# A change to a kernel

A Trainium2 kernel in raw Bass. Each change is traced through the code before it is run; then its result is given, and at the end why.

## The inputs

From the reference program:

~~~python
D_MODEL = 2048
BATCH = 1
SEQ = 256
DEPTH = 1
MEM_LEN = 256
CHUNK = 64
EPS = 1e-6
GLA_HEADS = 4
GLA_DK = D_MODEL // 16
GLA_DV = D_MODEL // 8
GLA_QK = GLA_HEADS * GLA_DK
GLA_V = GLA_HEADS * GLA_DV
GLA_RANK = 16
GLA_TAU = 16.0
GDN_HEADS = 8
GDN_DK = D_MODEL // 16
GDN_DV = D_MODEL // 16
GDN_QK = GDN_HEADS * GDN_DK
GDN_V = GDN_HEADS * GDN_DV
CONV_W = 4
XA_HEADS = 4
XA_DH = D_MODEL // 8
XA_W = XA_HEADS * XA_DH
N_BRANCH = 3
D_FF = ((8 * D_MODEL // 3 + 255) // 256) * 256
IN_SIZES = (GLA_QK, GLA_QK, GLA_V, GLA_RANK, GLA_V,
            2 * GDN_QK + GDN_V, GDN_HEADS, GDN_HEADS, GDN_V,
            XA_W, N_BRANCH * D_MODEL)
W_IN_COLS = sum(IN_SIZES)
kernel_name = "hybrid_gla_gdn_memxattn_macaron"
_drawn_inputs = setup_inputs
def setup_inputs(seed: int = 0) -> dict:
    key = jax.random.key(seed)
    ks = iter(list(jax.random.split(key, 40)))
    L = DEPTH
    def dense(shape, fan_in):
        return jax.random.normal(next(ks), shape, jnp.float32) * (fan_in ** -0.5)
    def gain(n):
        return 1.0 + 0.02 * jax.random.normal(next(ks), (L, n), jnp.float32)
    x = jax.random.normal(next(ks), (BATCH, SEQ, D_MODEL), jnp.float32)
    mem = jax.random.normal(next(ks), (BATCH, MEM_LEN, D_MODEL), jnp.float32)
    dt = jnp.exp(jax.random.uniform(next(ks), (L, GDN_HEADS), jnp.float32,
                                    jnp.log(1e-3), jnp.log(1e-1)))
    gdn_dt_bias = dt + jnp.log(-jnp.expm1(-dt))
    gdn_a_log = jnp.log(jax.random.uniform(next(ks), (L, GDN_HEADS), jnp.float32, 1.0, 16.0))
    return {
        "x": x,
        "mem": mem,
        "n_ffn1_pre": gain(D_MODEL),
        "w_ffn1_gu": dense((L, D_MODEL, 2 * D_FF), D_MODEL),
        "w_ffn1_down": dense((L, D_FF, D_MODEL), D_FF),
        "n_ffn1_post": gain(D_MODEL),
        "n_mix_pre": gain(D_MODEL),
        "w_in": dense((L, D_MODEL, W_IN_COLS), D_MODEL),
        "gla_w_lr2": dense((L, GLA_RANK, GLA_QK), GLA_RANK),
        "gla_b_lr": 0.1 * jax.random.normal(next(ks), (L, GLA_QK), jnp.float32),
        "gla_norm": gain(GLA_DV),
        "gdn_conv": dense((L, CONV_W, 2 * GDN_QK + GDN_V), CONV_W),
        "gdn_a_log": gdn_a_log,
        "gdn_dt_bias": gdn_dt_bias,
        "gdn_norm": gain(GDN_DV),
        "mem_norm": gain(D_MODEL),
        "w_mem_kv": dense((L, D_MODEL, 2 * XA_W), D_MODEL),
        "w_up_gla": dense((L, GLA_V, D_MODEL), GLA_V),
        "w_up_gdn": dense((L, GDN_V, D_MODEL), GDN_V),
        "w_up_xa": dense((L, XA_W, D_MODEL), XA_W),
        "w_out": dense((L, D_MODEL, D_MODEL), D_MODEL),
        "n_mix_post": gain(D_MODEL),
        "n_ffn2_pre": gain(D_MODEL),
        "w_ffn2_gu": dense((L, D_MODEL, 2 * D_FF), D_MODEL),
        "w_ffn2_down": dense((L, D_FF, D_MODEL), D_FF),
        "n_ffn2_post": gain(D_MODEL),
    }
def setup_inputs(seed=0):
    import zlib
    import numpy as np
    out = dict(_drawn_inputs(seed))
    spreads = {}
    factors = {'n_ffn1_pre': 2.868,
     'n_ffn1_post': 4.085,
     'gla_norm': 132.684,
     'gdn_norm': 132.445,
     'mem_norm': 29.717,
     'n_mix_post': 3.944,
     'n_ffn2_pre': 18.825,
     'n_ffn2_post': 93.76,
     'gla_b_lr': 2.807}
    for name, (base, spread) in spreads.items():
        noise = np.random.default_rng([zlib.crc32(name.encode()), seed]).standard_normal(out[name].shape)
        drawn = base * np.exp(spread * noise) if base else spread * noise
        out[name] = __import__('jax').numpy.asarray(drawn.astype(out[name].dtype))
    for name, factor in factors.items():
        out[name] = (out[name] * factor).astype(out[name].dtype)
    return out
~~~

## The kernel

This version passes the check below. Parts that the changes do not touch are left out, as marked.

~~~python
import math
import concourse.bass as bass
from concourse import mybir
from contextlib import ExitStack
D = 2048
SEQ = 256
P = 128
NT = SEQ // P
D_FF = ((8 * D // 3 + 255) // 256) * 256
CW = 512
UK = 2
RING = 4
# ... lines 13 to 40 left out
U_D, U_F, U_O = KT_D // UK, KT_F // UK, KT_O // UK
N_GU = D_FF // CW
# ... lines 43 to 48 left out
UB, QB = {}, {}
_u = _q = 0
for _name, _n in PHASES:
    UB[_name], QB[_name] = _u, _q
# ... lines 53 to 73 left out
SEVEN_AT = (2, 4, 6)
N7 = len(SEVEN_AT)
DOWN_AT = (4, 7, 10, 13, 16, 19)
D7 = len(DOWN_AT)
SIDES_AHEAD = 3
LAST_ORDER = (0, 1, 4, 2, 7, 3, 10, 5, 13, 6, 16, 8, 19, 9, 11, 12, 14, 15, 17, 18, 20, 21)
LAST_PAIRS = 14
LAST_AT = tuple(LAST_ORDER.index(k) for k in DOWN_AT)
# ... lines 82 to 91 left out
def hybrid_layer(nc, a, out, h_dram, mk_dram, mv_dram):
# ... lines 93 to 99 left out
    with ExitStack() as ctx:
        def sb(name, shape, dt=fp32):
            return ctx.enter_context(nc.sbuf_tensor(name, shape, dt))
        def overlay(*groups):
            made = {}
            most, size = 0, {fp32: 4, f32r: 4, mybir.dt.bfloat16: 2}
            for group in groups:
                total = 0
# ... lines 108 to 118 left out
        def sem(name):
            if name not in sems:
                sems[name] = ctx.enter_context(nc.semaphore(name))
            return sems[name]
# ... lines 123 to 171 left out
        down_hi, down_lo, down_a, down_side = (ov[k] for k in ("down_hi", "down_lo", "down_a", "down_side"))
# ... lines 173 to 189 left out
        wsum, wsum_hi, wsum_lo = ov["wsum"], ov["wsum_hi"], ov["wsum_lo"]
# ... lines 191 to 193 left out
        TOP, BOTTOM = slice(0, P), slice(P, 2 * P)
# ... lines 195 to 275 left out
        acc = ctx.enter_context(nc.psum_tensor("acc", [P, 2, NT, CW], fp32))
        mix = ctx.enter_context(nc.psum_tensor("mix", [P, 4, CW], fp32))
# ... lines 278 to 292 left out
        hi_ready, lo_ready, unit_used = sem("hi_ready"), sem("lo_ready"), sem("unit_used")
# ... lines 294 to 304 left out
        def sevens(f, i, s, per, j):
            if isinstance(i, int) and i > N_GU:
                return (f * ((N_GU - 1) * N7 + D7) + (N_GU - 1) * N7 + D7 * (i - N_GU) + s) * per + j
            return at((f * ((N_GU - 1) * N7 + D7) - N7) * per, i, N7 * per, s * per + j)
# ... lines 309 to 337 left out
        def _(sp):
            def load(n, j, pieces):
                s = j % RAW
                if not isinstance(n, int) or n >= RAW:
                    sp.wait_ge(unit_used, n - RAW + 1)
# ... lines 343 to 437 left out
        def _(pl):
# ... lines 439 to 464 left out
            for l in range(7):
                m = 1 << l
                nb = P // (2 * m)
                for h in range(2):
                    part = lev[:, l, :].rearrange("p (b h m) -> p b h m", h=2, m=m)[:, :, h, :]
                    first = (1 - h) * m
                    const(pl.memset(part, 1.0))
                    select(part, ALU.is_ge, 0.0, -first, [[-2 * m, nb], [0, m]], 1)
                    select(part, ALU.is_ge, 0.0, first + m - 1, [[2 * m, nb], [0, m]], -1)
# ... lines 474 to 485 left out
            def rsqrt(k, half=False, t=None):
                n = norm_at(k, t)
                ts = slice(0, NT) if t is None else slice(t, t + 1)
# ... lines 489 to 496 left out
            def fetch(c):
                if c == 0:
                    pl.wait_ge(unit_used, UB["mem"])
# ... lines 500 to 504 left out
                pl.dma_start(block_post[b][:, :], post.broadcast_to([P, D])).then_inc(sem("post_in"), 16)
# ... lines 506 to 508 left out
                pl.wait_ge(sem("rows_turned"), r + 1)
                if before:
                    pl.wait_ge(sem("rows_lo"), before)
                swap_quarters(dst, src, rows_swapped(r)[0])
            rsqrt(R_X)
            pl.engine_nop().then_inc(sem("act_lo"), 1)
# ... lines 515 to 521 stand in the diff
                    pl.wait_ge(sem("squared"), 8 * R_MEM + 2 * (c - 1))
                pl.dma_start(res[:, c % 2], mem_v[:, :, c * CW:(c + 1) * CW]).then_inc(sem(f"res_in{c % 2}"), 16)
            swap_rows(R_MEMORY + 2, swapped, turned, 2)
            swap_rows(R_MEMORY + 3, swapped, turned, 3)
            rsqrt(R_MEM)
            fetch(0)
# ... lines 528 to 534 left out
            pl.wait_ge(unit_used, UB["mem"])
# ... lines 536 to 552 left out
            pl.wait_ge(unit_used, UB["proj"])
# ... lines 554 to 558 left out
            for g in range(NG):
# ... lines 560 to 592 left out
                for i in range(BLOCK - 1):
# ... lines 594 to 597 left out
                    pl.tensor_tensor(xcol[:, :, i + 1:], xcol[:, :, i + 1:], term[:, :, i + 1:], ALU.subtract).then_inc(sem("substituted"), 1)
# ... lines 599 to 601 left out
            pl.wait_ge(unit_used, UB["up1"])
            fetch_block(1, a["n_mix_post"])
            swap_rows(R_MIXED + 2, m_swapped, m_turned, R_MIXED + 2)
            rsqrt(R_OUT, t=0)
            rsqrt(R_OUT, t=1)
            for c in range(4):
                store_h(1, c)
# ... lines 609 to 615 stand in the diff
        @block.tensor
        def _(pe):
            def unit(n, j, hi, lo, k0, par, first, last, before):
                s, l = j % RING, j % RAW
                pe.wait_ge(lo_ready, n + 1)
                if first and (not isinstance(before, int) or before > 0):
                    pe.wait_ge(acc_out[par], before)
                for k in range(UK):
                    for t in range(NT):
                        cols = slice(t * P, (t + 1) * P)
                        for m, (x, w) in enumerate(((hi, whi[:, s]), (hi, wlo[:, l]), (lo, whi[:, s]))):
                            ins = nc.tensor.matmul(acc[:, par, t, :], x[:, k0 + k, cols], w[:, k, :],
                                                   start=first and k == 0 and m == 0,
                                                   stop=last and k == UK - 1 and m == 2)
                ins.then_inc(unit_used, 1)
            def chunk(n0, j0, count, hi, lo, par, before, between=None, skip=0, skew=0):
                for j in range(skip, count - skew):
                    unit(n0 + j, j0 + j, hi, lo, UK * j, par, j == 0, j == count - 1, before)
                    if between is not None:
                        between(j0 + j)
            def front(f, q):
                n0, tq = UB[f"gu{f + 1}"], (T_X, T_H2)[f]
                if f == 1:
                    pe.wait_ge(acc_out[0], q)
                for t in range(NT):
                    for j in range(SKEW):
                        if t == 0:
                            pe.wait_ge(lo_ready, n0 + j + 1)
# ... lines 644 to 646 left out
                        for k in range(UK):
                            for m, (x, w) in enumerate(((x_hi, whi), (x_hi, wlo), (x_lo, whi))):
                                ins = nc.tensor.matmul(acc[:, 0, t, :], x[:, UK * j + k, t * P:(t + 1) * P], w[:, j, k, :],
                                                       start=j == 0 and k == 0 and m == 0, stop=False)
                        if t == 1:
                            ins.then_inc(unit_used, 1)
# ... lines 653 to 656 left out
            def back(n0, j0, count, hi, lo, par, after=None):
                for t in range(NT):
                    for j in range(count - SKEW, count):
                        if t == 0:
                            pe.wait_ge(lo_ready, n0 + j + 1)
                        for k in range(UK):
                            for m, (x, w) in enumerate(((hi, whi[:, (j0 + j) % RING]), (hi, wlo[:, (j0 + j) % RAW]),
                                                        (lo, whi[:, (j0 + j) % RING]))):
                                ins = nc.tensor.matmul(acc[:, par, t, :], x[:, UK * j + k, t * P:(t + 1) * P],
                                                       w[:, k, :], start=False,
                                                       stop=j == count - 1 and k == UK - 1 and m == 2)
                        if t == 1:
                            ins.then_inc(unit_used, 1)
                            if after is not None:
# ... lines 671 to 681 left out
            def gu(f, i, first):
                base, q = UB[f"gu{f + 1}"], QB[f"gu{f + 1}"] // 2
                def between(j):
                    if first and j < U_D - 1:
                        pe.wait_ge(t_lo, half_tiles((T_X, T_H2)[f]) + j + 2)
                    if first and f == 0 and j == U_D:
# ... lines 688 to 691 left out
                if first:
                    front(f, q)
                    pe.wait_ge(t_lo, half_tiles((T_X, T_H2)[f]) + SKEW + 1)
                for half in range(2):
                    chunk(at(base, i, 2 * U_D, half * U_D), half * U_D, U_D, x_hi, x_lo, half, q + i, between,
                          skip=SKEW if first and half == 0 else 0)
            def products(bank, sides, weights, start, stop):
                for m, (a, b) in enumerate(((0, 0), (0, 1), (1, 0))):
                    ins = nc.tensor.matmul(bank, sides[a], weights[b], start=start and m == 0, stop=stop and m == 2)
                return ins
            def pair_stage(f, i, count, n_of, x_hi, x_lo, seven_at, side_of, order=None, r0=0, ends=True):
# ... lines 703 to 705 left out
                kp = lambda q: q if order is None else order[q]
                w = lambda j, k: (whi[:, (r0 + j) % RING, k, :], wlo[:, (r0 + j) % RAW, k, :])
                def eight(q):
                    for c in range(2):
                        j = 2 * q + c
                        pe.wait_ge(lo_ready, n_of(j) + 1)
                        if i is N_GU and q == U_F - 2 and c == 0:
                            pe.wait_ge(sem("act_lo"), (f + 1) * N_GU + 1)
                        for t in range(NT):
                            if q == 0:
                                pe.wait_ge(*freed[c, t])
                            for k in range(UK):
                                rows, cols = UK * kp(q) + k, slice(t * P, (t + 1) * P)
                                ins = products(acc[:, c, t, :], (x_hi[:, rows, cols], x_lo[:, rows, cols]), w(j, k),
                                               q == 0 and k == 0, ends and q == count - 1 and k == UK - 1)
                            if ends and q == count - 1 and t == 0:
                                ins.then_inc(sem("row_done"), 1)
                        ins.then_inc(unit_used, 1)
                def seven(q, s):
                    g, u = 2 * q, 2 * q + 1
# ... lines 726 to 741 stand in the diff
                    else:
                        eight(q)
# ... lines 744 to 750 stand in the diff
                    return side_tile(s, m)
                if f == 0:
                    pe.wait_ge(sem("vecT_ready"), 3)
                pair_stage(f, i, QUADS, lambda j: at(base, i, 2 * U_D, j), x_hi, x_lo, SEVEN_AT, side_of)
# ... lines 755 to 761 stand in the diff
                    kp, c = last_unit(j)
                    r = 2 * U_F + j
                    if 0 in ts:
                        pe.wait_ge(lo_ready, base + r + 1)
                    for t in ts:
                        for k in range(UK):
                            rows, cols = UK * kp + k, slice(t * P, (t + 1) * P)
                            ins = products(acc[:, c, t, :], (act_hi[:, rows, cols], act_lo[:, rows, cols]),
# ... lines 770 to 772 left out
                if f and second:
                    pair_stage(f, N_GU + 1, LAST_PAIRS, lambda j: base + 2 * U_F + j, act_hi, act_lo, LAST_AT, side_of,
                               LAST_ORDER, 2 * U_F, False)
                    for j in range(2 * LAST_PAIRS, 2 * U_F - SKEW):
                        rest(j, (0, 1)).then_inc(unit_used, 1)
# ... lines 778 to 780 left out
                    for j in range(2 * U_F - SKEW, 2 * U_F):
                        rest(j, (1,)).then_inc(unit_used, 1)
                    return
                pe.wait_ge(sem("act_lo"), (f + 1) * N_GU)
                pair_stage(f, N_GU, U_F, lambda j: base + j, act_hi, act_lo, DOWN_AT, side_of)
# ... lines 786 to 853 left out
            def mixer_steps(slot, g):
                j = STEP_AT[slot]
                if j is None:
                    return
                qp = QB["proj"] // 2
                need = lambda name, n=None: pe.wait_ge(*(in_group(name, g) if n is None else (sem(name), n)))
# ... lines 860 to 1058 left out
        def _(ac):
            act = nc.scalar.activation
            def split(n, per_i, j):
                i, n0, per = per_i
                if isinstance(n, int):
                    l, loads = (n + LOOK) % RAW, (n + LOOK) // RAW + 1
                else:
                    l, loads = (n0 + j + LOOK) % RAW, i * (per // RAW) + ((n0 + j + LOOK) // RAW + 1)
                ac.wait_ge(raw_full[l], loads * LOADED)
                ac.wait_ge(unit_used, n + 1)
                act(whi[:, l % RING], raw[:, l], ACT.Copy).then_inc(hi_ready, 1)
            def slots(n0, i, per, tasks, until=None):
                for j in range(per):
                    if until is None or j + LOOK < until:
                        split(at(n0, i, per, j), (i, n0, per), j)
# ... lines 1074 to 1080 left out
            def square_rows(n, b, t):
# ... lines 1082 to 1084 left out
                else:
                    ac.wait_ge(unit_used, n + 1)
                ac.wait_ge(sem("squared"), 8 * k + 6 + t)
                act(junk[:, :], acc[:, 1, t, :], ACT.Square, accum_out=ssp[:, k, t, 3:4]).then_inc(sem("squared"), 1)
            def square_product(n, par, b, c):
                k = (None, R_OUT, R_D2)[b]
                ac.wait_ge(unit_used, n + 1)
                for t in range(NT):
# ... lines 1093 to 1095 left out
                    act(junk[:, :], acc[:, par, t, :], ACT.Square, accum_out=ssp[:, k, t, c:c + 1]).then_inc(sem("squared"), 1)
# ... lines 1097 to 1107 left out
            def upper(tq, dst, pair, gain=None, scale=1.0):
                v = mix[:, 2 * pair:2 * pair + 2, :].rearrange("p b (k s) -> p (b k) s", s=SEQ)
                ac.wait_ge(t_done, tq + 1)
                if gain is None:
# ... lines 1112 to 1126 left out
            def take_out(n, par, dst, k):
                ac.wait_ge(unit_used, n + 1)
                for t in range(NT):
                    ins = act(dst[:, t, :], acc[:, par, t, :], ACT.Copy, scale=rs[:, k, t:t + 1])
                ins.then_inc(acc_out[par], 1)
            def gu(f, i, first):
                n0, q = UB[f"gu{f + 1}"], QB[f"gu{f + 1}"] // 2
                def tasks(j):
                    if first and j in (1, 3):
                        first_upper(f, 2 + j // 2)
                    if first and 3 <= j < 7:
                        c = j - 3
                        squares((R_X, R_H2)[f], c, nat[:, :, c * CW:(c + 1) * CW])
                    if first and f == 0 and j == U_D:
# ... lines 1141 to 1145 left out
                    if j == U_D - 1:
# ... lines 1147 to 1150 left out
                        ac.wait_ge(unit_used, at(n0, i, 2 * U_D, j) + 1)
                        for t in range(NT):
                            act(gate_t(t), acc[:, 0, t, :], ACT.Silu,
                                scale=rs[:, (R_X, R_H2)[f], t:t + 1]).then_inc((sem("gate_row"), acc_out[0])[t], 1)
                    if j == 14:
                        ac.wait_ge(unit_used, at(n0, i, 2 * U_D, j) + 1)
                        ac.wait_ge(sem("side"), 5 * (D7 + 1) * f + 5)
                        act(seven_rows(x_hi)[:, :, 0, BOTTOM], side[:, :, 3, :], ACT.Copy)
                        for hi, lo, v in side_parts():
                            ins = act(hi, v, ACT.Copy)
                        ins.then_inc(sem("side_hi"), 1)
                slots(n0, i, 2 * U_D, tasks)
# ... lines 1163 to 1174 stand in the diff
                    ac.wait_ge(sem("product"), at(f * N_GU, i, 1, 0))
                act(gate_t(0, h), mix[:, 0, :], ACT.Copy).then_inc(sem("first_copied"), 1)
            def quads(f, i):
                n0, q = UB[f"gu{f + 1}"], QB[f"gu{f + 1}"] // 2
                def silu(t):
                    act(gate_t(t), gate_t(t), ACT.Silu, scale=rs[:, (R_X, R_H2)[f], t:t + 1]).then_inc(sem("gated"), 1)
                for j in range(2 * U_D):
                    split_pairs(f, i, SEVEN_AT, at(n0, i, 2 * U_D, j), (i, n0, 2 * U_D), j)
                    if j == UPPER_AT:
                        upper_act(f * N_GU - 1 + i, act_hi[:, ds(i * 4 - 4, 4), :])
                    if j == 2 * SEVEN_AT[-1]:
                        copy_first(f, i, at(n0, i, 2 * U_D, j))
# ... lines 1187 to 1193 left out
            def down(f):
                n0, q = UB[f"down{f + 1}"], QB[f"down{f + 1}"] // 2
                def tasks(j):
# ... lines 1197 to 1213 left out
                    if f == 1 and i == 1 and j == 2 * LAST_AT[-1]:
                        copy_first(f, N_GU + 1, n0 + 2 * U_F + j, 1)
# ... lines 1216 to 1230 left out
                for j in range(2 * U_F):
                    split_pairs(f, N_GU, DOWN_AT, n0 + j, (0, n0, 2 * U_F), j)
                    tasks(j)
                    if j % 2 == 0 and j // 2 + SIDES_AHEAD in DOWN_AT:
                        e = DOWN_AT.index(j // 2 + SIDES_AHEAD)
                        ac.wait_ge(sem("side"), 5 * (D7 + 1) * f + 5 * (e + 2))
                        act(down_hi[:, e], down_side[:, e % 2], ACT.Copy).then_inc(sem("down_hi"), 1)
                    if j == 2 * DOWN_AT[-1]:
                        copy_first(f, N_GU, n0 + j)
                i = 1
                if f == 0:
                    slots(n0, i, 2 * U_F, tasks)
                    return
                for j in range(2 * U_F):
                    if j + LOOK < 2 * U_F:
                        split_pairs(f, N_GU + 1, LAST_AT, n0 + 2 * U_F + j, (0, n0, 2 * U_F), j)
                    tasks(j)
            def memory():
                def tasks(j):
                    if j in (3, 5, 7, 9):
                        c = (j - 3) // 2
                        ac.wait_ge(unit_used, UB["mem"])
# ... lines 1253 to 1299 left out
            def mixer_steps(slot, g):
# ... lines 1301 to 1303 left out
                need = lambda name, n=None: ac.wait_ge(*(in_group(name, g) if n is None else (sem(name), n)))
# ... lines 1305 to 1517 left out
        def _(ve):
            tt, stt, ts = nc.vector.tensor_tensor, nc.vector.scalar_tensor_tensor, nc.vector.tensor_scalar
            def split(n, j):
                l = (n + LOOK) % RAW if isinstance(n, int) else (j + LOOK) % RAW
                ve.wait_ge(hi_ready, n + LOOK + 1)
                tt(wlo[:, l], raw[:, l], whi[:, l % RING].bitcast(fp32), ALU.subtract).then_inc(lo_ready, 1)
# ... lines 1524 to 1528 left out
            def lower(tq, dst, dst_hi, pair, gain=None, scale=None):
                v = mix[:, 2 * pair:2 * pair + 2, :].rearrange("p b (k s) -> p (b k) s", s=SEQ)
                hi = dst_hi.bitcast(fp32)
                if gain is not None:
                    for half in range(2):
                        ve.wait_ge(t_hi, half_tiles(tq) + half + 1)
                        for blk in (2 * half, 2 * half + 1):
                            ins = stt(dst[:, blk, :], v[:, blk, :], vecT[:, gain + blk:gain + blk + 1], hi[:, blk, :],
                                      ALU.mult, ALU.subtract)
# ... lines 1538 to 1540 left out
                if scale is not None:
                    ins = stt(dst, v, scale, hi, ALU.mult, ALU.subtract)
                else:
                    ins = tt(dst, v, hi, ALU.subtract)
# ... lines 1545 to 1548 left out
            def lower_rows(f, c, t):
                v = mix[:, 2 * c:2 * c + 2, :].rearrange("p b (k s) -> p (b k) s", s=SEQ)
                rows, gain = slice(t * P, (t + 1) * P), (0, 3 * KT_D)[f] + 4 * c
                for half in range(2):
# ... lines 1553 to 1556 left out
                    for blk in (2 * half, 2 * half + 1):
                        ins = stt(x_lo[:, 4 * c + blk, rows], v[:, blk, rows], vecT[:, gain + blk:gain + blk + 1],
                                  x_hi[:, 4 * c + blk, rows].bitcast(fp32), ALU.mult, ALU.subtract)
                    ins.then_inc(sem("first_lo") if t == 0 else t_lo, 1)
            def norm_sum(k, t=None):
                ts = slice(0, NT) if t is None else slice(t, t + 1)
                ve.wait_ge(sem("squared"), 8 * k + 8 - (t == 0))
                nc.vector.tensor_reduce(ssum[:, k, ts], ssp[:, k, ts], AXX, ALU.add).then_inc(sem("norm_sum"), 1)
            def residual_rows(b, t, c):
# ... lines 1566 to 1570 left out
                src = wsum[:, t, :] if (b, c) == (2, 3) else nat[:, t, cs]
# ... lines 1572 to 1583 left out
            def gu(f, i, first):
                n0, q = UB[f"gu{f + 1}"], QB[f"gu{f + 1}"] // 2
                k = (R_X, R_H2)[f]
                def tasks(j):
                    if first and j == 1:
                        first_lower(f, 2)
                    if first and j == 4:
                        first_lower(f, 3)
                    if first and j == 6:
# ... lines 1593 to 1595 left out
                    if j == 15:
                        ve.wait_ge(sem("side_hi"), f + 1)
                        tt(seven_rows(x_lo)[:, :, 0, BOTTOM], side[:, :, 3, :],
                           seven_rows(x_hi)[:, :, 0, BOTTOM].bitcast(fp32), ALU.subtract)
                        for hi, lo, v in side_parts():
                            ins = tt(lo, v, hi.bitcast(fp32), ALU.subtract)
                        ins.then_inc(sem("side_lo"), 1)
                    if j == 2 * U_D - 1:
                        ve.wait_ge(sem("norm_rs"), norm_at(k))
                        ve.wait_ge(unit_used, at(n0, i, 2 * U_D, j) + 1)
                        ve.wait_ge(acc_out[0], q + i + 1)
                        for t in range(NT):
                            stt(up_t(t), acc[:, 1, t, :], rs[:, k, t:t + 1], gate_t(t), ALU.mult,
# ... lines 1609 to 1611 left out
                slots(n0, i, 2 * U_D, tasks)
            def sides(f):
                xh, xl = seven_rows(x_hi).bitcast(fp32), seven_rows(x_lo).bitcast(fp32)
                a11, a12, a21, a22 = (a_sum[:, :, k, cols] for cols in (TOP, BOTTOM) for k in range(UK))
                step = lambda n: ve.wait_ge(sem("side"), 5 * (D7 + 1) * f + n)
# ... lines 1617 to 1622 left out
                tt(side[:, :, 3, :], a21, a22, ALU.subtract).then_inc(sem("side"), 1)
                tt(side[:, :, 1, :], a21, a11, ALU.subtract).then_inc(sem("side"), 1)
                step(2)
                tt(side[:, :, 0, :], a11, side[:, :, 3, :], ALU.subtract).then_inc(sem("side"), 1)
                step(4)
                tt(side[:, :, 2, :], a12, side[:, :, 0, :], ALU.subtract).then_inc(sem("side"), 1)
            def weight_sums(f, i, s, j, loads):
# ... lines 1630 to 1632 left out
                if s:
                    ve.wait_ge(sem("sum_used"), sevens(f, i, s, 1, 0))
                tt(wsum[:, 0, :], raw[:, g, 0, :], raw[:, u, 0, :], ALU.add).then_inc(sem("sums"), 1)
                ve.wait_ge(sem("sums"), sevens(f, i, s, 4, 1))
                tt(wsum[:, 1, :], wsum[:, 0, :], raw[:, u, 1, :], ALU.add).then_inc(sem("sums"), 1)
                tt(raw[:, u, 0, :], raw[:, u, 0, :], raw[:, u, 1, :], ALU.add).then_inc(sem("sums"), 1)
                ve.wait_ge(sem("sums"), sevens(f, i, s, 4, 2))
                tt(wsum[:, 2, :], wsum[:, 1, :], raw[:, g, 1, :], ALU.add).then_inc(sem("sums"), 1)
                ve.wait_ge(sem("sums"), sevens(f, i, s, 4, 4))
            def split_pair(n, j):
                g = (j + LOOK) % RAW - 1
                ve.wait_ge(hi_ready, n + LOOK + 1)
                tt(wlo[:, g:g + 2], raw[:, g:g + 2], whi[:, g % RING:g % RING + 2].bitcast(fp32),
                   ALU.subtract).then_inc(lo_ready, 2)
            def split_pairs(f, i, seven_at, n, j, loads, at_j=None):
                q = ((j if at_j is None else at_j) + LOOK) // 2
# ... lines 1649 to 1663 stand in the diff
                tt(gate_t(1, h), mix[:, 3, :], up_t(0, h), ALU.add).then_inc(sem("combined"), 1)
# ... lines 1665 to 1671 stand in the diff
                    ve.wait_ge(sem("combined"), per_chunk(f, i, 4, 2))
                    tt(up_t(1), mix[:, 1, :], gate_t(1), ALU.add).then_inc(sem("combined"), 1)
                    ve.wait_ge(unit_used, n + 1)
                    ve.wait_ge(sem("combined"), per_chunk(f, i, 4, 3))
                    tt(gate_t(1), acc[:, 0, 1, :], gate_t(1), ALU.subtract).then_inc(acc_out[0], 1)
                if j == 2 * count - 1:
# ... lines 1678 to 1680 left out
                    tt(up_t(0), acc[:, 1, 0, :], up_t(0), ALU.add).then_inc(sem("up_row"), 1)
                    ve.wait_ge(unit_used, n + 1)
                    tt(up_t(1), acc[:, 1, 1, :], up_t(1), ALU.add).then_inc(acc_out[1], 1)
            def quads(f, i):
                n0, q = UB[f"gu{f + 1}"], QB[f"gu{f + 1}"] // 2
                k = (R_X, R_H2)[f]
                def tasks(j):
# ... lines 1688 to 1692 left out
                    combine(f, i, lambda j: at(n0, i, 2 * U_D, j), QUADS, SEVEN_AT[-1], j)
                for j in range(2 * U_D):
                    tasks(j)
                    split_pairs(f, i, SEVEN_AT, at(n0, i, 2 * U_D, j), j, i * (2 * U_D // RAW) + ((n0 + j + LOOK) // RAW + 1))
# ... lines 1697 to 1701 left out
            def take_rows(n, b, t):
# ... lines 1703 to 1705 left out
                else:
                    ve.wait_ge(unit_used, n + 1)
                ve.wait_ge(sem("squared"), 8 * k + 6 + t + 1)
                tt(nat[:, t, cs], acc[:, 1, t, :], block_post[b][:, cs], ALU.mult).then_inc(sem("taken"), 1)
# ... lines 1710 to 1720 left out
            def lower_act(n, dst, hi):
                ve.wait_ge(sem("act_hi"), n + 1)
                v = lambda t: t.rearrange("p k (t q l) -> p (k t) q l", t=NT, l=32)
                tt(v(dst), swapped.rearrange("p (q b l) -> p b q l", q=4, l=32), v(hi).bitcast(fp32),
                   ALU.subtract).then_inc(sem("act_lo"), 1)
# ... lines 1726 to 1730 left out
            def lower_turned(dst, hi, src, gain, done):
                for k in range(4):
                    for t in range(NT):
                        scale = 0.5 if gain is None else vecT[:, gain + k:gain + k + 1]
                        ins = stt(by_token(dst)[:, k, t], by_block(src)[:, k, t], scale, by_token(hi)[:, k, t].bitcast(fp32),
                                  ALU.mult, ALU.subtract)
                ins.then_inc(done, 1)
            def take_product(n, par, b, c):
                ve.wait_ge(unit_used, n + 1)
                cs = slice(c * CW, (c + 1) * CW)
                if b == 0:
                    nc.vector.tensor_copy(nat[:, :, cs], acc[:, par]).then_inc(acc_out[par], 1)
                    return
                if c == 0:
                    ve.wait_ge(sem("post_in"), 16 * b)
                tt(nat[:, 1, cs], acc[:, par, 1, :], block_post[b][:, cs], ALU.mult).then_inc(sem("taken"), 1)
                ve.wait_ge(sem("squared"), 8 * (None, R_OUT, R_D2)[b] + 2 * c + 1)
                tt(nat[:, 0, cs], acc[:, par, 0, :], block_post[b][:, cs], ALU.mult).then_inc(sem("taken"), 1)
# ... lines 1749 to 1751 left out
            def down_sides(f, e):
                k, h = UK * DOWN_AT[e], e % 2
                a, side = down_a[:, h], down_side[:, h]
                step = lambda n: ve.wait_ge(sem("side"), 5 * (D7 + 1) * f + 5 * (e + 1) + n)
                if e == 0:
                    ve.wait_ge(unit_used, UB[f"down{f + 1}"])
                tt(a, act_hi[:, k:k + UK, :].bitcast(fp32), act_lo[:, k:k + UK, :].bitcast(fp32), ALU.add).then_inc(sem("side"), 1)
                step(1)
                tt(side[:, 3], a[:, 0, BOTTOM], a[:, 1, BOTTOM], ALU.subtract).then_inc(sem("side"), 1)
                tt(side[:, 1], a[:, 0, BOTTOM], a[:, 0, TOP], ALU.subtract).then_inc(sem("side"), 1)
                step(2)
                tt(side[:, 0], a[:, 0, TOP], side[:, 3], ALU.subtract).then_inc(sem("side"), 1)
                step(4)
                tt(side[:, 2], a[:, 1, TOP], side[:, 0], ALU.subtract).then_inc(sem("side"), 1)
            def down_sides_lower(f, e):
                ve.wait_ge(sem("down_hi"), f * D7 + e + 1)
                tt(down_lo[:, e], down_side[:, e % 2], down_hi[:, e].bitcast(fp32), ALU.subtract).then_inc(sem("down_lo"), 1)
            def scale_product(c):
                cs = slice(c * CW, (c + 1) * CW)
                if c == 0:
                    ve.wait_ge(sem("post_in"), 32)
                for t in range(NT):
                    ve.wait_ge(sem("squared"), 8 * R_D2 + 2 * c + t + 1)
                    tt(nat[:, t, cs], nat[:, t, cs], block_post[2][:, cs], ALU.mult).then_inc(sem("taken"), 1)
# ... lines 1776 to 1782 stand in the diff
                    tt(up_t(0, 1), mix[:, 1, :], up_t(0, 1), ALU.add).then_inc(sem("combined"), 1)
                if j in (LAST_GATE - 4, LAST_GATE - 2):
                    scale_product((j - LAST_GATE + 4) // 2)
                if j == LAST_GATE - 1:
                    ve.wait_ge(unit_used, n0 + j + 1)
                    ve.wait_ge(sem("combined"), per_chunk(1, i, 4, 4))
                    tt(gate_t(0, 1), acc[:, 0, 0, :], gate_t(0, 1), ALU.add)
                    tt(gate_t(1, 1), acc[:, 0, 1, :], gate_t(1, 1), ALU.subtract).then_inc(acc_out[0], 1)
# ... lines 1791 to 1793 left out
            def last_rows(t):
                i = N_GU + 1
                ve.wait_ge(*((sem("first_half"), 2), (unit_used, UB["down2"] + 4 * U_F))[t])
                ve.wait_ge(sem("combined"), per_chunk(1, i, 4, 4))
                tt(up_t(t, 1), acc[:, 1, t, :], up_t(t, 1), ALU.add).then_inc((sem("up_row"), acc_out[1])[t], 1)
                ve.wait_ge(*((sem("up_row"), rows_at(1, i, 1)), (acc_out[1], QB["down2"] // 2 + 2))[t])
                tt(wsum[:, t, :], up_t(t, 1), block_post[2][:, 3 * CW:], ALU.mult).then_inc(sem("taken"), 1)
            def down(f):
                n0, q = UB[f"down{f + 1}"], QB[f"down{f + 1}"] // 2
                def tasks(j):
# ... lines 1804 to 1822 left out
                    if f == 0 and i == 1 and j == 2 * U_F - 3:
                        ve.wait_ge(sem("rows_lo"), R_MEMORY + 4)
                        take_product(at(n0, i, 2 * U_F, U_F - 1), 0, 2 * f, 2)
                    if f == 0 and i == 1 and j == 2 * U_F - 1:
                        take_product(at(n0, i, 2 * U_F, j), 1, 0, 3)
                i = 0
                for j in range(2 * U_F):
                    tasks(j)
                    combine(f, N_GU, lambda j: n0 + j, U_F, DOWN_AT[-1], j)
                    if j % 2 == 0 and j // 2 + SIDES_AHEAD in DOWN_AT:
                        down_sides(f, DOWN_AT.index(j // 2 + SIDES_AHEAD))
                    split_pairs(f, N_GU, DOWN_AT, n0 + j, j, (n0 + j + LOOK) // RAW + 1)
                    if j % 2 == 1 and j // 2 + SIDES_AHEAD in DOWN_AT:
                        down_sides_lower(f, DOWN_AT.index(j // 2 + SIDES_AHEAD))
                i = 1
                if f == 0:
                    slots(n0, i, 2 * U_F, tasks)
                    return
                for j in range(2 * U_F):
                    tasks(j)
                    if j + LOOK < 2 * U_F:
                        split_pairs(f, N_GU + 1, LAST_AT, n0 + 2 * U_F + j, 2 * U_F + j, (n0 + 2 * U_F + j + LOOK) // RAW + 1, j)
            def memory():
                def tasks(j):
# ... lines 1847 to 1864 left out
                    if j == SPLIT_SMALL:
                        ve.wait_ge(*once("wsm_hi"))
                        tt(fold[:, :], ident[0:64, 0:32], ident[0:64, 32:64], ALU.add)
                        tt(wsml, wsm[:, :, :], wsmh.bitcast(fp32), ALU.subtract).then_inc(once("wsm_lo")[0], 1)
                slots(UB["mem"], 0, 4 * U_D, tasks)
            def small_steps(j):
# ... lines 1871 to 1875 left out
                if j == 4:
# ... lines 1877 to 1885 left out
                    tt(st[:, 6], st[:, 0], ghr[:, :, :].bitcast(fp32), ALU.subtract).then_inc(once("g_lo")[0], 1)
                    ve.wait_ge(*once("g_lo"))
                if j == 8:
# ... lines 1889 to 1892 left out
                    tt(stw[:, 0], mix[:, 2, 16:32].rearrange("p (t h) -> p t h", t=NT), st[:, 1], ALU.subtract).then_inc(once("g_rest")[0], 1)
# ... lines 1894 to 1898 left out
            def mixer_steps(slot, g):
# ... lines 1900 to 1902 left out
                need = lambda name, n=None: ve.wait_ge(*(in_group(name, g) if n is None else (sem(name), n)))
# ... lines 1904 to 1931 left out
                if j == SPLIT_SUMS:
                    need("sq_hi")
                    tt(sql[:, :, :], sq[:, :, :], sqh[:, :, :].bitcast(fp32), ALU.subtract).then_inc(sem("sq_split"), 1)
# ... lines 1935 to 1977 left out
                for i, l in enumerate(LEVELS):
# ... lines 1979 to 1982 left out
                    if j == 7 + 2 * l:
                        need("xz_done", g * 3 + i + 1)
                        upper = halves(xinv, l, 1)
                        tt(upper, upper, m4(1)[:, 0:2, :].rearrange("p h (t b m) -> p (h t) b m", t=NT, m=1 << l),
                           ALU.subtract).then_inc(sem("x_ready"), 1)
                        if i < 2:
                            left(i + 1)
                if j == 8:
                    need("xa_hi")
                    tt(o_lo[:, 2, ds(g * 2, 2), :], m2(3), o_hi[:, 2, ds(g * 2, 2), :].bitcast(fp32), ALU.subtract).then_inc(sem("xa_lo"), 1)
# ... lines 1993 to 2118 left out
            def up(p):
                def tasks(j):
                    if j % U_O == U_O - 1:
                        k = j // U_O
                        n, br = 2 * p + k // 3, k % 3
                        ve.wait_ge(unit_used, UB[f"up{p}"] + j + 1)
                        ve.wait_ge(sem("gate_ready"), 6 * p + k + 1)
                        if br == 0:
                            if n:
                                ve.wait_ge(sem("rows_turned"), R_MIXED + n)
                            stt(msum[:, :, :], gates[:, k], 1.0, acc[:, k % 2], ALU.add, ALU.mult).then_inc(acc_out[k % 2], 1)
                        else:
                            stt(mtmp[:, :, :], gates[:, k], 1.0, acc[:, k % 2], ALU.add, ALU.mult).then_inc(acc_out[k % 2], 1)
# ... lines 2132 to 2161 left out
            for s in range(RING):
# ... lines 2163 to 2165 left out
                tt(wlo[:, s], raw[:, s], whi[:, s].bitcast(fp32), ALU.subtract).then_inc(lo_ready, 1)
# ... lines 2167 to 2221 left out
~~~

## The check

Each version is built for the chip and then run in the instruction-level simulator with its race detector on. The run must end, and the outputs must be finite and agree with the reference within bounds. A version can fail by a data race, a semaphore race, a deadlock, NaN or inf, wrong values, a read of memory that it has not written, or a refusal by the build. The simulator fills memory that was never written with NaN and refuses most reads of bytes that still belong to an earlier tile.

## Change 1, to the kernel above

~~~diff
--- before.py
+++ after.py
@@ -515,7 +515,7 @@
             for n in range(N_GU):
                 swap_act(n)
             pl.wait_ge(sem("act_lo"), N_GU + 1)
-            pl.wait_ge(sem("sum_used"), sevens(0, N_GU, D7 - 1, 1, 1))
+            pl.wait_ge(unit_used, UB["down1"] + 2 * DOWN_AT[-1] + 2)
             for c in range(4):
                 if c >= 2:
                     swap_rows(R_MEMORY + c - 2, swapped, turned, c - 2)
@@ -609,7 +609,7 @@
             rsqrt(R_H2)
             for n in range(N_GU, 2 * N_GU):
                 swap_act(n)
-            pl.wait_ge(sem("sum_used"), sevens(1, N_GU + 1, D7 - 1, 1, 1))
+            pl.wait_ge(unit_used, UB["down2"] + 2 * U_F + 2 * LAST_AT[-1] + 2)
             fetch_block(2, a["n_ffn2_post"])
             rsqrt(R_D2, True, 0)
             rsqrt(R_D2, True, 1)
@@ -726,16 +726,16 @@
                     first, last = s == 0, s == len(seven_at) - 1
                     x = lambda k, cols: (x_hi[:, UK * kp(q) + k, cols], x_lo[:, UK * kp(q) + k, cols])
                     total = lambda m: (wsum_hi[:, m, :], wsum_lo[:, m, :])
+                    pe.wait_ge(sem("sum_lo"), sevens(f, i, s, 1, 1))
+                    products(mix[:, 1, :], side_of(s, 3), total(0), first, last)
+                    products(mix[:, 2, :], side_of(s, 0), total(1), first, last)
+                    products(acc[:, 0, 1, :], x(1, BOTTOM), total(2), False, False).then_inc(sem("sum_used"), 1)
                     pe.wait_ge(lo_ready, n_of(g) + 1)
                     products(mix[:, 0, :], x(0, TOP), w(g, 0), first, last)
                     products(acc[:, 0, 0, :], x(1, TOP), w(g, 1), False, False).then_inc(unit_used, 1)
                     pe.wait_ge(lo_ready, n_of(u) + 1)
                     products(mix[:, 3, :], side_of(s, 1), w(u, 0), first, last)
                     products(acc[:, 1, 0, :], side_of(s, 2), w(u, 1), False, False).then_inc(unit_used, 1)
-                    pe.wait_ge(sem("sum_lo"), sevens(f, i, s, 1, 1))
-                    products(mix[:, 1, :], side_of(s, 3), total(0), first, last)
-                    products(mix[:, 2, :], side_of(s, 0), total(1), first, last)
-                    products(acc[:, 0, 1, :], x(1, BOTTOM), total(2), False, False).then_inc(sem("sum_used"), 1)
                 for q in range(count):
                     if q in seven_at:
                         seven(q, seven_at.index(q))
@@ -744,7 +744,7 @@
             def quads(f, i):
                 base = UB[f"gu{f + 1}"]
                 def side_of(s, m):
-                    if s == 0 and m == 1:
+                    if s == 0 and m == 3:
                         pe.wait_ge(sem("side_lo"), f + 1)
                     if m == 3:
                         return tuple(v[:, UK * SEVEN_AT[s], BOTTOM] for v in (x_hi, x_lo))
@@ -755,7 +755,7 @@
             def down_pairs(f, second=False):
                 base = UB[f"down{f + 1}"]
                 def side_of(s, m):
-                    if m == 1:
+                    if m == 3:
                         pe.wait_ge(sem("down_lo"), f * D7 + s + 1)
                     return down_hi[:, s, m, :], down_lo[:, s, m, :]
                 def rest(j, ts):
@@ -1163,12 +1163,10 @@
             def split_pairs(f, i, seven_at, n, per_i, j):
                 q = (j + LOOK) // 2
                 s = seven_at.index(q) if q in seven_at else None
-                if s is not None and j % 2:
-                    ac.wait_ge(sem("sums"), sevens(f, i, s, 4, 3))
-                split(n, per_i, j)
-                if s is not None and j % 2:
+                if s is not None and j % 2 == 0:
                     ac.wait_ge(sem("sums"), sevens(f, i, s, 4, 4))
                     act(wsum_hi[:, :, :], wsum[:, :, :], ACT.Copy).then_inc(sem("sum_hi"), 1)
+                split(n, per_i, j)
             def copy_first(f, i, n, h=0):
                 ac.wait_ge(unit_used, n + 1)
                 if h == 0:
@@ -1649,15 +1647,15 @@
                 s = seven_at.index(q) if q in seven_at else None
                 if s is not None and j % 2 == 0:
                     weight_sums(f, i, s, j, loads)
+                if s is not None and j % 2 == 0:
+                    ve.wait_ge(sem("sum_hi"), sevens(f, i, s, 1, 1))
+                    tt(wsum_lo[:, :, :], wsum[:, :, :], wsum_hi[:, :, :].bitcast(fp32), ALU.subtract).then_inc(sem("sum_lo"), 1)
                 if s is not None:
                     split(n, j)
                 elif j % 2:
                     split_pair(n, j)
-                if s is not None and j % 2:
-                    ve.wait_ge(sem("sum_hi"), sevens(f, i, s, 1, 1))
-                    tt(wsum_lo[:, :, :], wsum[:, :, :], wsum_hi[:, :, :].bitcast(fp32), ALU.subtract).then_inc(sem("sum_lo"), 1)
-            def first_sums(f, i, s, h):
-                ve.wait_ge(sem("sum_used"), sevens(f, i, s, 1, 1))
+            def first_sums(f, i, n, h):
+                ve.wait_ge(unit_used, n)
                 ve.wait_ge(sem("first_copied"), per_chunk(f, i, 1, 1))
                 tt(up_t(0, h), mix[:, 2, :], gate_t(0, h), ALU.subtract).then_inc(sem("combined"), 1)
                 ve.wait_ge(sem("combined"), per_chunk(f, i, 4, 1))
@@ -1665,7 +1663,7 @@
             def combine(f, i, n_of, count, seven_last, j):
                 n = n_of(j)
                 if j == 2 * seven_last + 2:
-                    first_sums(f, i, (D7 if i is N_GU else N7) - 1, 0)
+                    first_sums(f, i, n, 0)
                 if j == 2 * count - 2:
                     ve.wait_ge(sem("row_done"), per_chunk(f, i, 2, 1))
                     tt(gate_t(0), acc[:, 0, 0, :], gate_t(0), ALU.add).then_inc(sem("gate_row"), 1)
@@ -1776,7 +1774,7 @@
             def last_tasks(j):
                 n0, q, i = UB["down2"] + 2 * U_F, QB["down2"] // 2, N_GU + 1
                 if j == 2 * LAST_AT[-1] + 2:
-                    first_sums(1, i, D7 - 1, 1)
+                    first_sums(1, i, n0 + j, 1)
                 if j == 2 * LAST_AT[-1] + 3:
                     ve.wait_ge(sem("combined"), per_chunk(1, i, 4, 2))
                     tt(up_t(1, 1), mix[:, 1, :], gate_t(1, 1), ALU.add).then_inc(sem("combined"), 1)
~~~

### Trace

1. Hunks in diff order.
 - Pool, two places: waits on `sum_used` become waits on `unit_used` at `UB["down1"] + 2*DOWN_AT[-1] + 2` and `UB["down2"] + 2*U_F + 2*LAST_AT[-1] + 2`.
 - Tensor `seven`: the three `total` groups (mix banks 1 and 2, `acc[:,0,1]`) and the `sum_lo` wait move ahead of the g and u groups.
 - `side_of`, in `quads` and `down_pairs`: the `side_lo`/`down_lo` wait moves from m == 1 to m == 3.
 - Scalar `split_pairs`: `wsum_hi` is made at even j, before `split`; the wait for `sums` +3 goes.
 - Vector `split_pairs`: `wsum_lo` is made at even j, before `split`.
 - `first_sums` waits `unit_used >= n`; both callers pass a unit count.

2. Numbers. `D_FF` = 5632, so U_F = 22 pairs of units per column pair and U_D = 8. `SEVEN_AT` gives units 4,5; 8,9; 12,13. `DOWN_AT` gives units 8,9; 14,15; up to 38,39. `LAST_AT`, from positions of 4, 7, 10, 13, 16, 19 in `LAST_ORDER`, is (2,4,6,8,10,12). `LOOK` is not printed; scalar `split` waits `unit_used >= n+1` and writes `whi[l % RING]` with RING = 4, consistent with a look-ahead of 4. The seven at q is then prepared at j = 2q-4.

3. Pool waits. Is everything that the old wait covered still finished? After the change the last matmul of a seven is `products(acc[:, 1, 0, :], side_of(s, 2), w(u, 1), ...)`, which increments `unit_used`; it is unit 2q+1, so the count after it is base + 2q + 2. For down1 that is base + 40, and for the last stage base + 44 + 26. The total groups are issued earlier on the same engine, and the Trainium skill's TensorE page states that matmuls start and complete in program order. So `wsum_hi`, `wsum_lo`, `down_hi` and `down_lo` have all been read by then. `wsum` was read before `sum_lo`, which the same seven waits on. Had the old `sum_used` wait been kept, sides 1 and 2 would have escaped it; the substitution fits the move.

4. `first_sums`. In `combine`, j = 2*seven_last + 2 and n = n_of(j). For quads this is base + 14, reached when unit 13 ends; for down1 base + 40; for the last stage `n0 + j` = n0 + 26. `mix[:,2]` is finished by the total group and `mix[:,3]` by the u group, both at or before that increment. `mix[:,0]` comes through `first_copied`, from `copy_first`, which waits n+1 for unit g, whose increment is after the mix 0 group. `mix[:,1]` is read later on the same engine. All operands are final.

5. Side waits. The first use in `seven` is now `side_of(s, 3)`, and the waits are on m == 3. In quads it reads x rows whose BOTTOM was replaced in `gu` at j 14 and 15; the vector replacement of `x_lo` precedes the `side_lo` increment, and the scalar one of `x_hi` precedes `side_hi`, which the vector engine waits for. Sides 0, 1 and 2 follow on the same queue. In down, `down_lo >= f*D7 + s + 1` comes before sides 3, 0, 1, 2. Closed.

6. PSUM. `mix` is four banks of 2 KiB and each `mix` group has its own start at s == 0, so no start clears another group's bits. `acc[:,0,1]` is written with start False, after `eight(0)` opened it, as q = 2 or 4 is the earliest seven. Could an earlier write of mix 1 hit a pending read from the previous chunk? The last printed reader in `combine` is vector `tt(up_t(1), mix[:, 1, :], ...)` at j = 2*count - 2; tensor's write needs `sum_lo` of the new seven, made by a later vector instruction. Mix 0 and 3 are written after that wait too. Scalar readers of mix before the first quads precede `sum_hi` in scalar's FIFO, and `sum_hi` precedes `sum_lo`. No unordered bank access.

7. Scalar counts. `sums` rises four times per seven: wsum 0, wsum 1, raw u, wsum 2. Scalar now waits for +4 at even j, then reads `wsum`; raw u's change is the third increment, so `split(u)` at the next j is covered. The vector engine ends `weight_sums` with a +4 wait, then waits `sum_hi` and reads `wsum` and `wsum_hi`. Both run once per seven, matching the +1 count.

8. Overwriting. s > 0: `weight_sums` waits `sum_used` for the s earlier sevens of the stage, so tensor has read the old `wsum_hi`/`wsum_lo` before `sums` reaches +4, and scalar's rewrite follows. s == 0: no `sum_used` wait is printed, so the earlier stage must cover it. Vector ran `first_sums` of that stage, with `unit_used` past its last seven, before this `weight_sums`; scalar's rewrite follows through `sums`. This was the place where the removed `sum_used` wait in `first_sums` could have hurt; step 3's order replaces it. The rewrite of `wsum_hi` no longer follows the scalar `unit_used` wait at that j, but for tensor readers the chain just given is sufficient. Other tenants of the overlay are left out.

9. Deadlock, tensor side. At an even vector step j, `lo_ready` covers units to j+3. Take quads j = 4 (s = 1, units 8,9): `weight_sums` wants `sum_used` of s = 0, at the start of tensor's unit 4. That needs `sum_lo` of s = 0, from vector step 0, plus `side_lo` from `gu`. Last stage j = 20: unit 20 was prepared at step 16. Down j = 34: previous seven at unit 32, prepared at step 28. Raw u = j+5 must be loaded; the load at worst waits on a unit whose splits already exist. `first_sums` at quads j = 14 wants units to 13, which have splits. No cycle.

10. Deadlock, scalar against vector. Vector at even j wants `sum_hi`, needing scalar through its tasks of j-1; the old `split` wanted `hi_ready` from that same scalar step, so nothing deeper is asked. Scalar at even j now wants the vector tasks of the same j finished, before its own tasks of j. Would a vector task at j in {0,4,8}, {4,10,...,34} or {0,4,...,20} need a scalar task of that same j? `down_sides` falls at 2, 8, ..., 32, and `down_sides_lower` at odd j, waiting on scalar's preceding even step. `combine` waits on `copy_first` two steps earlier. `UPPER_AT` and the vector lines for `lower_act` are left out, as are some down tasks, so that part cannot be settled; no printed pair makes a cycle.

11. Raw reuse. A new load of raw g waits for unit g, whose tensor group now follows `sum_lo` and thus all of `weight_sums`. Vector `split` reads also precede `lo_ready`. Closed.

12. Weighing. No fault is found in printed lines. The riskiest access is scalar's earlier rewrite of `wsum_hi` for s == 0, closed by `ve.wait_ge(unit_used, n)` in `first_sums` and the ordered last matmul of `seven`. The remaining doubt is a same-step wait between vector and scalar tasks in omitted lines. The forecast is a pass.

Verdict before the run: it passes the check (chance of passing: 80 in 100).

### Result

The version passed the check. It also gave the right result on a Trainium2 chip.

## Why change 1 passed

A near version failed with a data race:

~~~text
RaceCondition: Single-core race (core 0)
WRITE(post_ffn2) without proper synchronization with prior op READ(down_lo) which is PE instruction #10481, but this WRITE is only synchronized with PE instructions through #10469. The current op is SDMA packets on SWDGE queue 0 (qPoolDynamic) engines 0,1,2,3,4,5,6,7,8,9,10,11,12,13,14,15 (#623 on engine 0).
Prior Instruction I-10240 :  PE Matmult out=[dt.float32@acc_set+1024:[[2048, 128], [1, 512]]] in=[dt.float32r@whi_set+1536:[[4096, 128], [1, 512]], dt.float32r@down_lo_set+2816:[[3072, 128], [1, 128]]] start_tensor_calc=False stop_tensor_calc=False tile_size=(128, 128) tile_position=(0, 0)  update:S[unit_used]++1
[cut]
~~~

From that version to this one:

~~~diff
--- before.py
+++ after.py
@@ -516,5 +516,5 @@
                 swap_act(n)
             pl.wait_ge(sem("act_lo"), N_GU + 1)
-            pl.wait_ge(sem("sum_used"), sevens(0, N_GU, D7 - 1, 1, 1))
+            pl.wait_ge(unit_used, UB["down1"] + 2 * DOWN_AT[-1] + 2)
             for c in range(4):
                 if c >= 2:
@@ -610,5 +610,5 @@
             for n in range(N_GU, 2 * N_GU):
                 swap_act(n)
-            pl.wait_ge(sem("sum_used"), sevens(1, N_GU + 1, D7 - 1, 1, 1))
+            pl.wait_ge(unit_used, UB["down2"] + 2 * U_F + 2 * LAST_AT[-1] + 2)
             fetch_block(2, a["n_ffn2_post"])
             rsqrt(R_D2, True, 0)
@@ -1655,6 +1655,6 @@
                 elif j % 2:
                     split_pair(n, j)
-            def first_sums(f, i, s, h):
-                ve.wait_ge(sem("sum_used"), sevens(f, i, s, 1, 1))
+            def first_sums(f, i, n, h):
+                ve.wait_ge(unit_used, n)
                 ve.wait_ge(sem("first_copied"), per_chunk(f, i, 1, 1))
                 tt(up_t(0, h), mix[:, 2, :], gate_t(0, h), ALU.subtract).then_inc(sem("combined"), 1)
@@ -1664,5 +1664,5 @@
                 n = n_of(j)
                 if j == 2 * seven_last + 2:
-                    first_sums(f, i, (D7 if i is N_GU else N7) - 1, 0)
+                    first_sums(f, i, n, 0)
                 if j == 2 * count - 2:
                     ve.wait_ge(sem("row_done"), per_chunk(f, i, 2, 1))
@@ -1775,5 +1775,5 @@
                 n0, q, i = UB["down2"] + 2 * U_F, QB["down2"] // 2, N_GU + 1
                 if j == 2 * LAST_AT[-1] + 2:
-                    first_sums(1, i, D7 - 1, 1)
+                    first_sums(1, i, n0 + j, 1)
                 if j == 2 * LAST_AT[-1] + 3:
                     ve.wait_ge(sem("combined"), per_chunk(1, i, 4, 2))
~~~

The weak point was Pool's release of the overlaid memory. `seven` now issues the three `total` groups first, so the matmul carrying `sum_used` is no longer the last of a seven. Four `products` groups follow it, and two of them read sides 1 and 2.

The line that keeps it right is `pl.wait_ge(unit_used, UB["down2"] + 2 * U_F + 2 * LAST_AT[-1] + 2)` before `fetch_block(2, a["n_ffn2_post"])`. Its count, base + 44 + 26, is reached only when the group of `side_of(s, 2)` ends. The Trainium skill's TensorE page says matmuls complete in program order, so all earlier readers have finished too.

The near version still waited on `sum_used` there. Its message names that group: the output at `acc_set+1024` is `acc[:, 1, 0, :]`, the `down_lo` offset 2816 = 5 × 512 + 256 is likely s = 5, m = 2, and the instruction updates `unit_used`. Synchronization reached only #10469, while the reader is #10481. The gap of 12 equals four groups of three matmuls, which fits `sum_used` sitting at #10469. The write of `post_ffn2` therefore raced with the read of `down_lo`. The deciding rule, that a wait covers only work up to its incrementing instruction, comes from the code and the message.

The trace in hindsight. The forecast was right, and step 3 decided it: "sides 1 and 2 would have escaped it" is what the near version's message shows for side 2.

Step 12 misplaces the risk: "The riskiest access is scalar's earlier rewrite of `wsum_hi`". The `sum_used` matmul is itself the last reader of `wsum_hi` in a seven, so even the old wait covered that buffer; the exposed one that the message names was `down_lo`, overwritten by Pool's DMA.

The counts base + 40, base + 14 and base + 44 + 26, and the step sets 0, 4, 8 and 4 to 34, recompute correctly. Step 2's `LOOK` of 4 was inferred. Steps 8 and 10 left overlay tenants and some tasks open; the pass settles those for the simulator, and the correct chip result adds no fault there.

To carry over. When matmul groups are reordered around a semaphore increment, recheck each wait on that semaphore: list the buffers it releases, overlaid ones included, and confirm that their last reader is not issued after the incrementing matmul.
